# A change to a kernel

A Trainium2 kernel in Tile. Each change is traced through the code before it is run; then its result is given, and at the end why.

## The inputs

From the reference program:

~~~python
D_MODEL = 1024
BATCH = 1
SEQ = 512
DEPTH = 2
N_EVEN = (DEPTH + 1) // 2
N_ODD = DEPTH // 2
GLA_HEADS = 4
GLA_DV = D_MODEL // (2 * GLA_HEADS)
GLA_DK = GLA_DV // 2
GLA_RANK = 16
GLA_GATE_NORM = 16.0
GLA_CHUNK = 16
HGRN_HEADS = 4
HGRN_DV = D_MODEL // (2 * HGRN_HEADS)
HGRN_DK = HGRN_DV // 2
HGRN_CHUNK = 16
HGRN_MIN_F = 1e-20
RET_HEADS = 4
RET_DK = D_MODEL // (2 * RET_HEADS)
RET_DV = (3 * D_MODEL) // (4 * RET_HEADS)
RET_CHUNK = 64
ROPE_BASE = 10000.0
S5_WIDTH = D_MODEL // 4
S5_GROUP_CH = 16
S5_GROUPS = S5_WIDTH // S5_GROUP_CH
S5_STATE = 64
FFN_DIM = ((8 * D_MODEL // 3 + 255) // 256) * 256
CONV_WIDTH = 3
EPS = 1e-6
EVEN_COLS = (GLA_HEADS * GLA_DK, GLA_HEADS * GLA_DK, GLA_HEADS * GLA_DV, GLA_HEADS * GLA_DV, GLA_RANK, GLA_RANK,
             HGRN_HEADS * HGRN_DK, HGRN_HEADS * HGRN_DK, HGRN_HEADS * HGRN_DK, HGRN_HEADS * HGRN_DV, HGRN_HEADS * HGRN_DV)
EVEN_IN = sum(EVEN_COLS)
ODD_IN = sum(ODD_COLS)
F32 = jnp.float32
~~~

The reference program's inputs, by name, type and shape:

~~~text
x: float32 [1, 512, 1024]
mix_norm_g: float32 [2, 1024]
ffn_norm_g: float32 [2, 1024]
final_norm_g: float32 [1024]
w_in_even: float32 [1, 1024, 3360]
w_out_even: float32 [1, 1024, 1024]
gla_wa2: float32 [1, 2, 16, 256]
gla_ba: float32 [1, 2, 256]
gla_norm_g: float32 [1, 512]
hgrn_lb_logits: float32 [2, 1, 256]
hgrn_norm_g: float32 [1, 512]
w_in_odd: float32 [1, 1024, 2816]
w_out_odd: float32 [1, 1024, 1024]
ret_norm_g: float32 [1, 768]
s5_lam_re: float32 [1, 2, 16, 64]
s5_lam_im: float32 [1, 2, 16, 64]
s5_log_dt: float32 [1, 2, 16]
s5_b_re: float32 [1, 16, 64, 16]
s5_b_im: float32 [1, 16, 64, 16]
s5_c_re: float32 [1, 16, 16, 64]
s5_c_im: float32 [1, 16, 16, 64]
s5_d: float32 [1, 256]
s5_glu_w: float32 [1, 256, 256]
s5_glu_b: float32 [1, 256]
ffn_w_up: float32 [2, 1024, 5632]
ffn_conv_w: float32 [2, 3, 5632]
ffn_conv_b: float32 [2, 5632]
ffn_w_down: float32 [2, 2816, 1024]
~~~

## The kernel

This version passes the check below. Parts that the changes do not touch are left out, as marked.

~~~python
import math
from contextlib import ExitStack
import numpy as np
import concourse.bass as bass
import concourse.tile as tile
from concourse import mybir
from concourse.masks import make_identity
F32 = mybir.dt.float32
F32R = mybir.dt.float32r
I32 = mybir.dt.int32
AF = mybir.ActivationFunctionType
ALU = mybir.AluOpType
PSUM = bass.MemoryType.PSUM
S = 512
D = 1024
KD = D // 128
FF = 2816
MF = FF // 128
EPS = 1e-6
S5PAD = 48
W = {
# ... lines 22 to 36 left out
class Sched:
# ... lines 38 to 46 left out
    def chain(self, gen, wait=0.0):
        c = {"gen": gen, "t": self.now + wait, "cond": None, "done": False}
        self.chains.append(c)
        return c
    def prefetch(self):
        n = 0
        for j in self.jobs:
            for i, l in enumerate(j["loads"] if j else ()):
# ... lines 55 to 59 left out
    def step(self):
# ... lines 61 to 76 left out
        try:
            self.block = next(g)
# ... lines 79 to 82 left out
    def advance(self, c):
        try:
            v = next(c["gen"])
# ... lines 86 to 113 left out
class Net:
    def __init__(self, ctx, tc, I, out):
        self.tc, self.nc, self.I, self.out = tc, tc.nc, I, out
        nc = self.nc
        self.sch = Sched(self.chunk, 3)
# ... lines 119 to 121 left out
        self.small = ctx.enter_context(tc.tile_pool(name="small", bufs=1))
        self.small.tile([128, 48], F32, tag="pad1", name="pad1", bufs=1)
        self.dram = ctx.enter_context(
            tc.tile_pool(name="dram", bufs=1, space=bass.MemoryType.DRAM))
        self.ident = self.ctile([128, 128], "ident")
# ... lines 127 to 139 left out
    def stile(self, shape, tag, name, bufs=1):
        return self.small.tile(shape, F32, tag=tag, name=name, bufs=bufs)
# ... lines 142 to 146 left out
    def load_split(self, raw, shape, name):
# ... lines 148 to 152 left out
        eng = nc.vector
# ... lines 154 to 158 left out
    def mm(self, ps, a, b, start=True, stop=True, cost=None):
        self.nc.tensor.matmul(ps, a, b, start=start, stop=stop)
        r = b.dtype == F32R
        one = max(b.free_size() * (0.4167 if r else 0.8333) + 2.5, a.free_size() * 0.8333)
        self.sch.now += cost or one * (1 if r else 2)
# ... lines 164 to 167 left out
    def xmm(self, ps, ch, ks=range(KD)):
        for k in ks:
            self.mm3(ps, (ch[0][:, k, :], ch[1][:, k, :]), (self.xh[k], self.xl[k]),
                     k == 0, k == KD - 1)
            yield
    def norm_start(self, which, name):
        self.nw, self.nn, self.rbc, self.later = which, name, None, []
        self.xh, self.xl = [None] * KD, [None] * KD
        self.acc = self.actp.tile([128, S], F32, tag="nacc", name=f"nacc_{name}", bufs=1)
    def norm_sq(self, k, x):
# ... lines 178 to 180 left out
        else:
            sq = self.actp.tile([128, S], F32, tag="nsq", name=f"nsq_{self.nn}{k}", bufs=2)
            nc.scalar.activation(sq, x, AF.Square)
            eng = nc.vector if k == KD - 1 else nc.gpsimd
# ... lines 185 to 193 left out
        nc.scalar.activation(hi, x, AF.Copy, scale=g)
# ... lines 195 to 215 left out
    def norm_end(self, new_ps, wait=2800.0):
        col = self.colsum_rstd(self.acc, D, new_ps("cs_" + self.nn), self.nn)
        yield wait
        ps = new_ps("bc_" + self.nn)
# ... lines 220 to 222 left out
        self.rcol, self.rbc, self.rps = col, bc, ps
        for fn in self.later:
            fn()
    def scaled(self, fn):
        if self.rbc is None:
            self.later.append(fn)
        else:
            fn()
    def ffn(self, L, env, x, nxt, side=None, tail=None):
        tc, nc = self.tc, self.nc
        with ExitStack() as st:
            fp = st.enter_context(tc.tile_pool(name=f"ffn{L}", bufs=1, reuse_waits="tile"))
            pu = st.enter_context(
                tc.tile_pool(name=f"pu{L}", bufs=1, space=PSUM, reuse_waits="tile"))
            fq = st.enter_context(tc.tile_pool(name=f"ffu{L}", bufs=1, reuse_waits="tile"))
# ... lines 238 to 246 left out
            def up_evac(m, pss):
                cs = []
                for half in range(2):
                    j = m + MF * half
                    u = upad[(2 * m + half) % 4]
                    nc.vector.tensor_tensor(
                        out=u[:, 1 : S + 1], in0=pss[half], in1=self.rbc, op=ALU.mult)
                    c = fq.tile([128, S], F32, tag=f"c{half}", name=f"c{L}_{m}_{half}", bufs=2)
                    cw = self.convp[:, L, j, :]
                    nc.scalar.activation(
                        c, u[:, 1 : S + 1], AF.Identity, scale=cw[:, 1:2], bias=cw[:, 3:4])
                    for tap, o in ((0, 0), (2, 2)):
                        nc.vector.scalar_tensor_tensor(
                            out=c, in0=u[:, o : o + S], scalar=cw[:, tap : tap + 1], in1=c,
                            op0=ALU.mult, op1=ALU.add)
                    cs.append(c)
                sa = fq.tile([128, S], F32, tag="sa", name=f"sa{L}_{m}", bufs=2)
                nc.scalar.activation(sa, cs[0], AF.Silu)
                g = fq.tile([128, S], F32, tag="g", name=f"g{L}_{m}", bufs=2)
                nc.vector.tensor_tensor(out=g, in0=sa, in1=cs[1], op=ALU.mult)
                h = fp.tile([128, S], F32R, tag="gh", name=f"gh{L}_{m}", bufs=9)
                l = fp.tile([128, S], F32R, tag="gl", name=f"gl{L}_{m}", bufs=9)
                nc.scalar.activation(h, g, AF.Copy)
                nc.vector.tensor_tensor(out=l, in0=g, in1=h.bitcast(F32), op=ALU.subtract)
                gh[m], gl[m] = h, l
            def up(m, half, ch):
                ps = new_ps("up", f"pu{L}_{m}_{half}", 4)
                yield from self.xmm(ps, ch)
                pss[m, half] = ps
                if half:
                    pair = [pss.pop((m, h)) for h in range(2)]
                    self.scaled(lambda: up_evac(m, pair))
            def down(r, ks, *chs):
                ms = ROUNDS[r]
                late = len(ms) - (len(ks) > 1)
                pd = [new_ps("dn", f"pd{L}_{r}_{k}", 3) for k in ks]
                for part in (range(late), range(late, len(ms))):
                    for ch, ps in zip(chs, pd):
                        for i in part:
                            self.mm3(ps, (ch[0][:, i, :], ch[1][:, i, :]), (gh[ms[i]], gl[ms[i]]),
                                     i == 0, i == len(ms) - 1)
                            yield
                for k, ps in zip(ks, pd):
                    nc.vector.tensor_tensor(out=x[k], in0=ps, in1=x[k], op=ALU.add)
                    if r == len(ROUNDS) - 1:
                        nxt(k, x[k])
            def last(ks, *chs):
                ms = ROUNDS[-1]
                pd = [new_ps("dn", f"pl{L}_{k}", 3) for k in ks]
                for half in range(2):
                    c = slice(256 * half, 256 * half + 256)
                    for k, ch, ps in zip(ks, chs, pd):
                        for i, m in enumerate(ms):
                            self.mm3(ps[:, c], (ch[0][:, i, :], ch[1][:, i, :]),
                                     (gh[m][:, c], gl[m][:, c]), i == 0, i == len(ms) - 1)
                            yield
                        nc.vector.tensor_tensor(
                            out=x[k][:, c], in0=ps[:, c], in1=x[k][:, c], op=ALU.add)
                        tail(k, half, lambda n: new_ps("up", n, 4))
            pss = {}
            env.update(up=up, down=down, last=last)
            self.sch.chain(self.norm_end(lambda n: new_ps("sm", n, 1), W[f"f{L}_bc"]), W[f"f{L}_cs"])
            if side:
                self.sch.chain(side(lambda shape, n: pu.tile(
                    shape, F32, tag="sm", name=n, bufs=1)), 10000.0)
            self.sch.run()
    def ffn_jobs(self, L):
        env, J = {}, self.sch.job
        def up(m):
            for half in range(2):
                J(lambda ch, m=m, half=half: env["up"](m, half, ch),
                  [(self.I[f"w_up{L}"][m, half], (KD, 128), f"u{L}_{m}_{half}")])
        done = -1
        for r, ms in enumerate(ROUNDS):
            upto = min(ms[-1] + 1, MF - 1)
            for m in range(done + 1, upto + 1):
                up(m)
            done = upto
            groups = [[k] for k in range(KD)]
            if r == len(ROUNDS) - 1:
                groups[0:2] = [[0, 1]]
                if L:
                    groups[-3:] = [[5, 6, 7]]
            for ks in groups:
                J(lambda *chs, r=r, ks=ks: env["down"](r, ks, *chs) if len(ks) < 3 else env["last"](ks, *chs),
                  [(self.I[f"w_down{L}_{r}"][k], (len(ms), 128), f"d{L}_{r}_{k}") for k in ks])
        self.sch.barrier()
        return env
    def even(self):
        tc, nc, I = self.tc, self.nc, self.I
        V, G = nc.vector, nc.gpsimd
# ... lines 338 to 345 stand in the diff
            return pe.tile([128, S], F32, tag="pj", name=name, bufs=2)
        def hd_ps(shape, name):
            return pe.tile(shape, F32, tag="hd", name=name, bufs=3)
# ... lines 349 to 367 stand in the diff
        lb = self.stile([128, 4], "lb", "lb")
        oml = self.stile([128, 4], "oml", "oml")
        V.tensor_tensor(out=lb, in0=lbl, in1=lbl, op=ALU.subtract)
        nc.scalar.activation(lb, lb, AF.Exp)
        V.reciprocal(oml, lb)
        V.tensor_tensor(out=lb, in0=lb, in1=oml, op=ALU.mult)
        V.tensor_tensor(out=lb, in0=lb, in1=lb, op=ALU.subtract)
        V.tensor_scalar(out=oml, in0=lb, scalar1=-1.0, scalar2=1.0, op0=ALU.mult, op1=ALU.add)
        P, AS, VV, O, RG, Y = {}, {}, {}, {}, {}, {}
        lr = et([32, S], "r", "lr", 2)
# ... lines 378 to 384 stand in the diff
            for k in range(KD):
                self.mm3(ps[0:32], (ch[0][:, k, :], ch[1][:, k, :]), (self.xh[k], self.xl[k]),
                         k == 0, k == KD - 1)
# ... lines 388 to 516 stand in the diff
            self.sch.chain(attend(p), W[f"at{p}"])
        def j_v(g, s4, *chs):
            if chs:
                VV[g] = chs
            ps = pj_ps(f"v{g}_{s4}")
            sl = slice(128 * s4, 128 * s4 + 128)
            for k in range(KD):
                c = VV[g][k // 2]
                self.mm3(ps, (self.xh[k][:, sl], self.xl[k][:, sl]),
                         (c[0][:, k % 2, :], c[1][:, k % 2, :]), k == 0, k == KD - 1)
                yield
            v = self.actp.tile([128, S], F32, tag="xres", name=f"v{g}_{s4}", bufs=KD)
            nc.scalar.activation(v, ps, AF.Copy, scale=self.rcol[:, s4 : s4 + 1])
            VV[g, s4] = v
        def attend(p):
# ... lines 532 to 564 stand in the diff
            for e in range(2):
                u = 2 * p + e
                ps = hd_ps([128, 4, 128], f"o{u}")
# ... lines 568 to 574 stand in the diff
                V.tensor_reduce(out=ss, in_=sq, axis=mybir.AxisListType.X, op=ALU.add)
                col = self.rstd(ss, 128, 4, f"o{u}")
                o = et([128, 4, 128], "o", f"o{u}", 2)
                V.tensor_tensor(
                    out=o, in0=ps, in1=col.unsqueeze(2).to_broadcast([128, 4, 128]), op=ALU.mult)
                rest.append((u, o))
            att.add(p)
            for u, o in rest:
                yield W[f"cs{p}"]
                pt = sm_ps(f"oT{u}")
                for J in range(4):
                    nc.tensor.transpose(pt[:, 128 * J : 128 * J + 128], o[:, J, :], self.ident)
                    self.sch.now += 109
                o = o.rearrange("p a b -> p (a b)")
                if u not in RG:
                    nc.scalar.activation(o, pt, AF.Copy)
                    pt = o
                O[u] = (pt, o)
                finish(u)
        def j_gate(u, ch):
            ps = pj_ps(f"p_g{u}")
            yield from self.xmm(ps, ch)
            r = et([128, S], "r", f"r{u}", 2)
            V.tensor_tensor(out=r, in0=ps, in1=self.rbc, op=ALU.mult)
            nc.scalar.activation(r, r, AF.Silu)
            RG[u] = r
            finish(u)
        def finish(u):
            if u not in O or u not in RG:
                return
            (pt, o), r = O[u], RG[u]
            V.scalar_tensor_tensor(
                out=o, in0=pt, scalar=gn[:, u : u + 1], in1=r, op0=ALU.mult, op1=ALU.mult)
            if u < 4:
                hi = et([128, S], "yh", f"yh{u}", 4, F32R)
                lo = et([128, S], "yl", f"yl{u}", 4, F32R)
            else:
                hi = self.actp.tile([128, S], F32R, tag="xh", name=f"yh{u}", bufs=KD)
                lo = self.actp.tile([128, S], F32R, tag="xl", name=f"yl{u}", bufs=KD)
            nc.scalar.activation(hi, o, AF.Copy)
            V.tensor_tensor(out=lo, in0=o, in1=hi.bitcast(F32), op=ALU.subtract)
            Y[u] = (hi, lo)
            fin.add(u)
        x = [None] * KD
        def j_out(ns, early, *chs):
            pss = []
            for i, n in enumerate(ns):
                xt = self.actp.tile([128, S], F32, tag="xres", name=f"x0_{n}", bufs=KD)
                nc.sync.dma_start(out=xt, in_=I["xT"][:, n, :])
                x[n] = xt
                pss.append(pj_ps(f"wo0_{n}") if i < 2 else
                           pe.tile([128, S], F32, tag="sc", name=f"wo0_{n}", bufs=2))
            order = [4, 5, 6, 7, 0, 1, 2, 3] if n == KD - 1 else list(range(KD))
            for ks in (order[:early], order[early:]):
                for ps, ch in zip(pss, chs):
                    for k in ks:
                        yield lambda k=k: k in Y
                        self.mm3(ps, (ch[0][:, k, :], ch[1][:, k, :]), Y[k],
                                 k == order[0], k == order[-1])
            for n, ps in zip(ns, pss):
                V.tensor_tensor(out=x[n], in0=ps, in1=x[n], op=ALU.add)
                if n == 0:
                    self.norm_start(1, "f0")
                self.norm_tile(n, x[n])
        J = self.sch.job
        J(j_lr, [(I["we_lr"], (KD, 32), "lr")])
        def jw(fn, args, src, name, cond=None):
            J(lambda ch: fn(*args, ch), [(src, (KD, 128), name)], cond)
        def jv(g):
            for s4 in range(4):
                J(lambda *c, s4=s4: j_v(g, s4, *c),
                  [(I["we_v"][g, i], (2, S), f"v{g}_{i}") for i in range(4)] if s4 == 0 else [])
# ... lines 647 to 658 stand in the diff
            {"v": jv, "g": jg, "h": jh}[o[0]](int(o[1]))
        for ns in ((0, 1, 2, 3), (4,), (5,), (6,), (7,)):
            J(lambda *c, ns=ns: j_out(ns, 6 if len(ns) > 1 else KD, *c),
              [(I["w_out0"][n], (KD, 128), f"wo0_{n}") for n in ns])
        self.sch.barrier()
        env = self.ffn_jobs(0)
        self.sch.chain(self.norm_end(sm_ps, W["m0_bc"]), W["m0_cs"])
        self.sch.run()
        st.close()
        return x, env
    def s5_params(self, new_ps):
        tc, nc, I = self.tc, self.nc, self.I
        V, G = nc.vector, nc.gpsimd
        sp = self.s5pool
        def T(shape, name, bufs=1, tag=None):
            return sp.tile(shape, F32, tag=tag or name, name=name, bufs=bufs)
        lam = T([128, 3, 16], "s5lam")
        tc.keep_in_program_order(nc.sync.dma_start(out=lam, in_=I["s5_lam"]))
        b = T([128, 2, 16, 16], "s5b", tag="s5zr")
        nc.sync.dma_start(out=b, in_=I["s5_b"])
        c = T([128, 2, 16, 16], "s5c")
        nc.sync.dma_start(out=c, in_=I["s5_c"])
        dsk = T([16, 16], "s5d")
        nc.sync.dma_start(out=dsk, in_=I["s5_d"])
        ec = T([128, 32], "s5e")
        T([128, S5PAD], "s5pad")
        G.memset(ec, float(np.e))
        tmp = T([128, 8, 32], "s5tmp")
        def tt(o, x, y, op, eng=V):
            ins = eng.tensor_tensor(out=o, in0=x, in1=y, op=op)
            if eng is G:
                tc.keep_in_program_order(ins)
        def cmul(o, x, y, t1, t2):
            for _ in spread(o, x, y, t1, t2, V, 0.0):
                pass
        def spread(o, x, y, t1, t2, eng, gap, conj=False):
            tt(t1, x[0], y[0], ALU.mult, eng)
            tt(t2, x[1], y[1], ALU.mult, eng)
            yield gap
            tt(o[0], t1, t2, ALU.add if conj else ALU.subtract, eng)
            tt(t1, x[0], y[1], ALU.mult, eng)
            yield gap
            tt(t2, x[1], y[0], ALU.mult, eng)
            tt(o[1], t1, t2, ALU.subtract if conj else ALU.add, eng)
            yield gap
        lr, li = lam[:, 0, :], lam[:, 1, :]
        tc.keep_in_program_order(
            V.tensor_scalar(out=lr, in0=lr, scalar1=-1e-4, scalar2=None, op0=ALU.min))
        dt = lam[:, 2, :]
        tt(dt, ec[:, 0:16], dt, ALU.pow, G)
        mag = T([128, 1, 16], "s5mag")
        tt(mag[:, 0, :], lr, dt, ALU.mult)
        tt(mag[:, 0, :], ec[:, 0:16], mag[:, 0, :], ALU.pow, G)
        rho8 = self.rho8
        r = T([128, 2, 16], "s5r")
        tc.keep_in_program_order(V.tensor_tensor(out=r[:, 0, :], in0=li, in1=dt, op=ALU.mult))
        V.tensor_scalar(out=r[:, 1, :], in0=r[:, 0, :], scalar1=8.0, scalar2=None, op0=ALU.mult)
        rf = r.rearrange("p a g -> p (a g)")
        t0, t1, t2, t3 = (tmp[:, j, :] for j in range(4))
        sn, cs = tmp[:, 4, :], tmp[:, 5, :]
# ... lines 719 to 723 left out
        V.tensor_scalar(out=t0, in0=rf, scalar1=float(1.0 / two_pi), scalar2=big, op0=ALU.mult, op1=ALU.add)
        V.tensor_scalar(out=t0, in0=t0, scalar1=-big, scalar2=None, op0=ALU.add)
        for cc in (c1, c2, c3):
            V.scalar_tensor_tensor(out=rf, in0=t0, scalar=-cc, in1=rf, op0=ALU.mult, op1=ALU.add)
        V.tensor_scalar(out=rf, in0=rf, scalar1=0.25, scalar2=None, op0=ALU.mult)
        tt(t0, rf, rf, ALU.mult)
        def poly(o, cf):
            V.tensor_scalar(out=o, in0=t0, scalar1=cf[-1], scalar2=cf[-2], op0=ALU.mult, op1=ALU.add)
            for q in cf[-3::-1]:
                tt(o, o, t0, ALU.mult)
                V.tensor_scalar(out=o, in0=o, scalar1=q, scalar2=None, op0=ALU.add)
        yield W["s5l"]
        poly(sn, [(-1.0) ** j / math.factorial(2 * j + 1) for j in range(6)])
        tt(sn, sn, rf, ALU.mult)
        yield W["s5l"]
        poly(cs, [(-1.0) ** j / math.factorial(2 * j) for j in range(7)])
        def norm1(cc, ss, t):
            tt(t, cc, cc, ALU.mult)
            w = tmp[:, 7, 0 : t.shape[-1]]
            tt(w, ss, ss, ALU.mult)
            tt(t, t, w, ALU.add)
            V.tensor_scalar(out=t, in0=t, scalar1=-0.5, scalar2=1.5, op0=ALU.mult, op1=ALU.add)
# ... lines 746 to 759 left out
        for _ in range(2):
# ... lines 761 to 776 left out
        V.tensor_scalar(out=nr, in0=ar, scalar1=-1.0, scalar2=None, op0=ALU.add)
# ... lines 778 to 813 left out
        for d in range(2):
            pp = slice(64 * d, 64 * d + 64)
            V.tensor_copy(bz[pp, :, :, 32 * d : 32 * d + 16], bb[pp])
        V.tensor_scalar(out=c[:, 1], in0=c[:, 1], scalar1=-1.0, scalar2=None, op0=ALU.mult)
# ... lines 818 to 836 left out
        for Q in range(4):
# ... lines 838 to 882 left out
    def odd(self, env):
        tc, nc, I = self.tc, self.nc, self.I
        V, G = nc.vector, nc.gpsimd
        st = ExitStack()
        op = st.enter_context(tc.tile_pool(name="odd", bufs=1, reuse_waits="tile"))
        po = st.enter_context(tc.tile_pool(name="po", bufs=1, space=PSUM, reuse_waits="tile"))
        def ot(shape, tag, name, bufs, dt=F32):
            return op.tile(shape, dt, tag=tag, name=name, bufs=bufs)
        def pj_ps(name):
            return po.tile([128, S], F32, tag="pj", name=name, bufs=2)
# ... lines 893 to 924 left out
        def s5():
# ... lines 926 to 1016 left out
            ch = [t.rearrange("p (i k w) -> p i k w", i=2, k=2) for t in split(raw, "gluw")]
# ... lines 1018 to 1071 left out
        def head(h):
# ... lines 1073 to 1075 left out
            A = []
            for J in range(4):
                sl = slice(128 * J, 128 * J + 128)
                ps = po.tile([128, S], F32, tag="sc", name=f"rs{h}_{J}", bufs=2)
# ... lines 1080 to 1149 left out
                           po.tile([128, S], F32, tag="sc", name=f"wo1_{n}", bufs=2))
# ... lines 1151 to 1169 left out
    def odd_jobs(self):
        env, I, J = {}, self.I, self.sch.job
        def jw(fn, args, src, name, cond=None):
            J(lambda ch: env[fn](*args, ch), [(src, (KD, 128), name)], cond)
# ... lines 1174 to 1197 left out
        for ns in ((0, 1, 2, 3), (4,), (5,), (6,), (7,)):
            J(lambda *c, ns=ns: env["out"](ns, 6 if len(ns) > 1 else KD, *c),
              [(I["w_out1"][n], (KD, 128), f"wo1_{n}") for n in ns])
        self.sch.barrier()
# ... lines 1202 to 1213 left out
    def start(self, acc2, sq2, warm):
        nc = self.nc
        for _ in range(10):
# ... lines 1217 to 1230 left out
        for k, x in enumerate(xs):
            if k % 2 == 0:
                self.norm_sq(k, x)
            else:
                t = acc2 if k == 1 else sq2
                nc.vector.tensor_tensor(out=t, in0=x, in1=x, op=ALU.mult)
                if k > 1:
                    nc.vector.tensor_tensor(out=acc2, in0=acc2, in1=sq2, op=ALU.add)
        nc.vector.tensor_tensor(out=self.acc, in0=self.acc, in1=acc2, op=ALU.add)
        return first, second
    def run(self):
# ... lines 1242 to 1250 left out
        with tc.tile_pool(name="s5p", bufs=1, reuse_waits="tile") as sp:
# ... lines 1252 to 1254 left out
        V, G = nc.vector, nc.gpsimd
        gain = lambda k: self.gains[:, 4, k : k + 1]
        def after1(k, xk):
# ... lines 1258 to 1261 left out
            nc.scalar.activation(xk, xk, AF.Copy, scale=gain(k))
        def tail(k, half, new_ps):
            c = slice(256 * half, 256 * half + 256)
            xk = x[k][:, c]
            sq = self.actp.tile([128, 256], F32, tag="nsq", name=f"nsq_fin{k}{half}", bufs=2)
            nc.scalar.activation(sq, xk, AF.Square)
            if k < KD - 1:
                V.tensor_tensor(out=self.acc[:, c], in0=self.acc[:, c], in1=sq, op=ALU.add)
                nc.scalar.activation(xk, xk, AF.Copy, scale=gain(k))
            else:
                self.sch.chain(finish(half, sq, new_ps), W["fin_cs"] * (1 - half))
        def finish(half, sq, new_ps):
            c = slice(256 * half, 256 * half + 256)
            ps = new_ps(f"cs_fin{half}")
            one = self.ones[:, 0:1]
            for i in range(2):
                p = slice(128 * i, 128 * i + 128)
                self.mm(ps[:, i : i + 1], self.acc[:, c][:, p], one, True, False)
                self.mm(ps[:, i : i + 1], sq[:, p], one, False, True)
            col = self.rstd(ps, D, 2, f"fin{half}")
            yield W["fin_bc"] * (1 - half)
            bc = new_ps(f"bc_fin{half}")
            self.rows(col, bc)
            bc = bc[:, 0:256]
            rb = self.actp.tile([128, 256], F32, tag="rstd", name=f"rstd_fin{half}", bufs=1)
            nc.scalar.activation(rb, bc, AF.Copy)
            V.scalar_tensor_tensor(
                out=x[7][:, c], in0=x[7][:, c], scalar=gain(7), in1=bc, op0=ALU.mult, op1=ALU.mult)
            for k in (4, 5, 6):
                G.tensor_tensor(out=x[k][:, c], in0=x[k][:, c], in1=rb, op=ALU.mult)
            for k in (0, 1, 2, 3):
                V.tensor_tensor(out=x[k][:, c], in0=x[k][:, c], in1=bc, op=ALU.mult)
            for i, k in enumerate((7, 0, 4, 1, 5, 2, 6, 3)):
                q = nc.scalar if half and i % 2 else nc.sync
# ... lines 1296 to 1298 left out
def layout(inp):
    f = np.ascontiguousarray
    a = {}
    col = lambda v: np.asarray(v).reshape(KD, 128).T
    a["gains"] = f(np.stack(
        [col(inp["mix_norm_g"][0]), col(inp["ffn_norm_g"][0]), col(inp["mix_norm_g"][1]),
         col(inp["ffn_norm_g"][1]), col(inp["final_norm_g"])], axis=1))
    cw = np.asarray(inp["ffn_conv_w"])
    cb = np.asarray(inp["ffn_conv_b"])
    cp = np.concatenate([cw, cb[:, None, :]], axis=1)
    a["convp"] = f(cp.reshape(2, 4, 44, 128).transpose(3, 0, 2, 1))
    a["xT"] = f(np.asarray(inp["x"])[0].T.reshape(KD, 128, S).transpose(1, 0, 2))
    for L in range(2):
        w = np.asarray(inp["ffn_w_up"][L]).reshape(KD, 128, 2, MF, 128)
        a[f"w_up{L}"] = f(w.transpose(3, 2, 1, 0, 4).reshape(MF, 2, 128, KD * 128))
        w = np.asarray(inp["ffn_w_down"][L]).reshape(MF, 128, 8, 128)
        for r, ms in enumerate(ROUNDS):
            a[f"w_down{L}_{r}"] = f(
                w[ms[0] : ms[-1] + 1].transpose(2, 1, 0, 3).reshape(8, 128, len(ms) * 128))
    w = np.asarray(inp["w_in_even"][0])
    cuts = np.cumsum([256, 256, 512, 512, 16, 16, 256, 256, 256, 512, 512])[:-1]
# ... lines 1320 to 1331 stand in the diff
    a["we_g"] = f(np.stack(
# ... lines 1333 to 1348 stand in the diff
    blk = lambda m, i: ntile(m[:, 128 * i : 128 * i + 128])
    a["wo_qk"] = f(np.stack([np.stack([blk(rq, h), blk(rk, h)]) for h in range(4)]))
    perm = np.arange(256).reshape(2, 8, 16).transpose(0, 2, 1).reshape(256)
    su = su[:, perm]
    a["wo_su"] = f(np.stack([blk(su, i) for i in range(2)]))
    a["wo_g"] = f(np.stack([blk(rg, i) for i in range(6)]))
    a["wo_v"] = f(rv.reshape(4, 2, 128, 2, 384).transpose(3, 0, 2, 1, 4).reshape(2, 4, 128, 768))
    wo = np.asarray(inp["w_out_odd"][0])
    wo = np.concatenate([wo[:768], wo[768:][perm]], axis=0)
    a["w_out1"] = f(np.stack([blk(wo, n) for n in range(KD)]))
    a["ret_gn"] = f(np.asarray(inp["ret_norm_g"][0]).reshape(6, 128).T)
    g = np.asarray(inp["s5_glu_w"][0])[perm][:, perm].reshape(2, 128, 2, 128)
    a["s5_glu_w"] = f(g.transpose(2, 1, 0, 3).reshape(2, 128, 256))
    a["s5_glu_b"] = f(np.asarray(inp["s5_glu_b"][0])[perm].reshape(2, 128).T)
    lam = [np.asarray(inp[n][0]).transpose(0, 2, 1).reshape(128, 16) for n in ("s5_lam_re", "s5_lam_im")]
    ldt = np.broadcast_to(np.asarray(inp["s5_log_dt"][0])[:, None, :], (2, 64, 16)).reshape(128, 16)
    a["s5_lam"] = f(np.stack(lam + [ldt], axis=1))
    dup = lambda m: np.concatenate([m, m], axis=0)
    a["s5_b"] = f(dup(np.stack(
        [np.asarray(inp[n][0]).transpose(1, 0, 2) for n in ("s5_b_re", "s5_b_im")], axis=1)))
    a["s5_c"] = f(dup(np.stack(
        [np.asarray(inp[n][0]).transpose(2, 0, 1) for n in ("s5_c_re", "s5_c_im")], axis=1)))
    a["s5_d"] = f(np.asarray(inp["s5_d"][0]).reshape(16, 16).T)
    a.update(tables())
    return a
def tables():
    t = {}
    inv = np.float32(10000.0) ** (-np.arange(64, dtype=np.float32) / np.float32(64))
    ang = np.arange(S, dtype=np.float32)[:, None] * inv[None, :].astype(np.float32)
    cos, sin = np.cos(ang).T, np.sin(ang).T
    t["rope"] = np.ascontiguousarray(np.stack(
        [np.concatenate([cos, cos]), np.concatenate([sin, -sin])], axis=1).astype(np.float32))
    d = np.arange(896)[None, :] - 384 - np.arange(128)[:, None]
    out = []
    for h in range(4):
        lf, lb = np.log1p(-(2.0 ** (-5.0 - h))), np.log1p(-(2.0 ** (-5.5 - h)))
        m = np.where(d >= 0, np.exp(lf * np.maximum(d, 0)), 0.0)
        m = m + np.where(d <= 0, np.exp(lb * np.maximum(-d, 0)), 0.0)
# ... lines 1387 to 1389 left out
def kernel(**inputs):
    import concourse.bacc as bacc
    from concourse.bass_utils import run_bass_kernel_spmd
# ... lines 1393 to 1404 left out
    return np.ascontiguousarray(got.transpose(1, 0, 2).reshape(D, S).T[None])
~~~

## The check

Each version is built for the chip and then run in the instruction-level simulator with its race detector on. The run must end, and the outputs must be finite and agree with the reference within bounds. A version can fail by a data race, a semaphore race, a deadlock, NaN or inf, wrong values, a read of memory that it has not written, or a refusal by the build. The simulator fills memory that was never written with NaN and refuses most reads of bytes that still belong to an earlier tile. Tile gives a tile its slot at its first write; tiles of one tag take their slots in the order in which the code first writes them, while other ready work may be reordered; a deadlock over slots is found when the kernel is built.

## Change 1, to the kernel above

~~~diff
--- before.py
+++ after.py
@@ -338,8 +338,9 @@
         st = ExitStack()
         ep = st.enter_context(tc.tile_pool(name="even", bufs=1, reuse_waits="tile"))
         pe = st.enter_context(tc.tile_pool(name="pe", bufs=1, space=PSUM, reuse_waits="tile"))
-        LV = [1, 2, 4, 8, 16]
+        LV = [1, 2, 4, 8, 16, 32]
         S2 = 2 * S
+        KW, AW = S2 + 128, S2 + 8
         def et(shape, tag, name, bufs, dt=F32):
             return ep.tile(shape, dt, tag=tag, name=name, bufs=bufs)
         def pj_ps(name):
@@ -349,19 +350,16 @@
         def sm_ps(name):
             return pe.tile([128, S], F32, tag="sm", name=name, bufs=1)
         em = st.enter_context(tc.tile_pool(name="evenm", bufs=1, reuse_waits="tile"))
-        masks = em.tile([128, 5, 32], I32, tag="masks", name="masks", bufs=1)
+        masks = em.tile([128, 6, 64], I32, tag="masks", name="masks", bufs=1)
         ba = self.stile([128, 4], "ba", "ba")
         gn = self.stile([128, 8], "gn", "gn")
         wa = et([32, 4, 128], "wa", "wa", 1)
         G.memset(wa, 0.0)
         lbl = self.stile([128, 4], "lbl", "lbl")
-        qz = [et([128, S2], f"qz{i}", f"qz{i}", 1) for i in range(5)]
-        for i, t in enumerate(qz):
-            (V if i % 2 else G).memset(t, 0.0)
         first = self.start(et([128, S], "o", "acc2", 2), et([128, S], "o", "sq2", 2), sm_ps("warm"))
         for d in range(2):
             nc.sync.dma_start(
-                out=wa[16 * d : 16 * d + 16, :, 64 * d : 64 * d + 64], in_=I["gla_wa2"][d])
+                out=wa[16 * d : 16 * d + 16, d::2, :], in_=I["gla_wa2"][d])
         for t, n in ((ba, "gla_ba"), (lbl, "hgrn_lb"), (masks, "masks"), (gn, "even_gn"),
                      (self.convp, "convp")):
             nc.sync.dma_start(out=t, in_=I[n])
@@ -378,7 +376,7 @@
         att, emitted, fin = set(), set(), set()
         def pair(p):
             if p not in P:
-                P[p] = [et([128, 2, S], n, f"{n}{p}", 2) for n in "qka"]
+                P[p] = [et([128, w], n, f"{n}{p}", 2) for n, w in (("q", S2), ("k", KW), ("a", AW))]
             return P[p]
         def j_lr(ch):
             ps = hd_ps([128, S], "p_lr")
@@ -388,129 +386,131 @@
                 yield
             self.scaled(lambda: V.tensor_tensor(
                 out=lr, in0=ps[0:32], in1=self.rbc[0:32], op=ALU.mult))
-        def j_qk(u, ch):
-            ps = pj_ps(f"p_qk{u}") if u < 2 else hd_ps([128, S], f"p_qk{u}")
+        def dirs(x):
+            return x[:, 0:S2].rearrange("p (d s) -> p d s", d=2)
+        def j_q(p, ch):
+            ps = pj_ps(f"p_q{p}")
             yield from self.xmm(ps, ch)
-            self.scaled(lambda: self.sch.chain(prep_gla(u, ps)))
-        def prep_gla(u, ps):
-            p, e = divmod(u, 2)
-            q, k, a = pair(p)
-            rbc = self.rbc
-            V.tensor_tensor(out=q[0:64, e], in0=ps[0:64], in1=rbc[0:64], op=ALU.mult)
-            V.scalar_tensor_tensor(
-                out=k[0:64, e], in0=ps[64:128], scalar=0.125, in1=rbc[64:128],
-                op0=ALU.mult, op1=ALU.mult)
-            V.tensor_tensor(out=q[64:128, e], in0=ps[0:64], in1=rbc[0:64], op=ALU.mult)
-            V.scalar_tensor_tensor(
-                out=k[64:128, e], in0=ps[64:128], scalar=0.125, in1=rbc[64:128],
-                op0=ALU.mult, op1=ALU.mult)
-            pz = hd_ps([128, S], f"z{u}")
-            self.mm(pz, wa[:, u, :], lr)
-            b = ba[:, u : u + 1]
-            t = et([128, S], "e", f"e{u}", 2)
-            nc.scalar.activation(t, pz, AF.Abs, bias=b)
-            V.tensor_scalar(
-                out=a[:, e], in0=pz, scalar1=b, scalar2=0.0, op0=ALU.add, op1=ALU.min)
-            nc.scalar.activation(t, t, AF.Exp, scale=-1.0)
-            nc.scalar.activation(t, t, AF.Ln, bias=1.0)
-            V.tensor_tensor(out=a[:, e], in0=a[:, e], in1=t, op=ALU.subtract)
-            if e:
-                nc.scalar.activation(a, a, AF.Exp, scale=1.0 / 16.0)
-                self.sch.chain(scores(p), W[f"sc{p}"])
+            q = dirs(pair(p)[0])
+            def evac():
+                V.tensor_tensor(out=q[:, 0], in0=ps, in1=self.rbc, op=ALU.mult)
+                nc.scalar.activation(q[:, 1], q[:, 0], AF.Copy)
+            self.scaled(evac)
+        def j_k(p, ch):
+            ps = pj_ps(f"p_k{p}") if p == 0 else hd_ps([128, S], f"p_k{p}")
+            yield from self.xmm(ps, ch)
+            k = dirs(pair(p)[1])
+            def evac():
+                V.scalar_tensor_tensor(
+                    out=k[:, 0], in0=ps, scalar=0.125, in1=self.rbc, op0=ALU.mult, op1=ALU.mult)
+                nc.scalar.activation(k[:, 1], k[:, 0], AF.Copy)
+                self.sch.chain(gates(p))
+            self.scaled(evac)
+        def gates(p):
+            af = pair(p)[2]
+            a = dirs(af)
+            for d in range(2):
+                i = 2 * p + d
+                pz = hd_ps([128, S], f"z{i}")
+                self.mm(pz, wa[:, i, :], lr)
+                b = ba[:, i : i + 1]
+                t = et([128, S], "e", f"e{i}", 2)
+                nc.scalar.activation(t, pz, AF.Abs, bias=b)
+                V.tensor_scalar(
+                    out=a[:, d], in0=pz, scalar1=b, scalar2=0.0, op0=ALU.add, op1=ALU.min)
+                nc.scalar.activation(t, t, AF.Exp, scale=-1.0)
+                nc.scalar.activation(t, t, AF.Ln, bias=1.0)
+                V.tensor_tensor(out=a[:, d], in0=a[:, d], in1=t, op=ALU.subtract)
+            nc.scalar.activation(af[:, 0:S2], af[:, 0:S2], AF.Exp, scale=1.0 / 16.0)
+            self.sch.chain(scores(p), W[f"sc{p}"])
             return
             yield
         def j_hq(p, ch):
             ps = pj_ps(f"p_hq{p}")
             yield from self.xmm(ps, ch)
-            q, k, a = pair(p)
+            q = dirs(pair(p)[0])
             tmp = et([128, S], "e", f"hq{p}", 2)
             V.tensor_tensor(out=tmp, in0=ps, in1=self.rbc, op=ALU.mult)
-            for e in range(2):
-                for o in (0, 64):
-                    nc.scalar.activation(q[o : o + 64, e], tmp[64 * e : 64 * e + 64], AF.Silu)
-        def j_hz(p, e, ch):
-            hh = 2 * (p - 2) + e
-            ps = pj_ps(f"p_hz{hh}")
+            for d in range(2):
+                nc.scalar.activation(q[:, d], tmp, AF.Silu)
+        def j_hz(p, d, ch):
+            i = 2 * (p - 2) + d
+            ps = pj_ps(f"p_hz{i}")
             yield from self.xmm(ps, ch)
-            q, k, a = pair(p)
-            z = et([128, S], "e", f"hz{hh}", 2)
+            q, k, a = (dirs(x) for x in pair(p))
+            z = et([128, S], "e", f"hz{i}", 2)
             V.tensor_tensor(out=z, in0=ps, in1=self.rbc, op=ALU.mult)
-            nc.scalar.activation(a[:, e], z, AF.Sigmoid)
-            nc.scalar.activation(k[:, e], z, AF.Sigmoid, scale=-1.0)
-            om = oml[:, hh : hh + 1]
-            V.tensor_scalar(out=a[:, e], in0=a[:, e], scalar1=om, scalar2=lb[:, hh : hh + 1],
+            nc.scalar.activation(a[:, d], z, AF.Sigmoid)
+            nc.scalar.activation(k[:, d], z, AF.Sigmoid, scale=-1.0)
+            om = oml[:, i : i + 1]
+            V.tensor_scalar(out=a[:, d], in0=a[:, d], scalar1=om, scalar2=lb[:, i : i + 1],
                             op0=ALU.mult, op1=ALU.add)
-            V.tensor_scalar(out=k[:, e], in0=k[:, e], scalar1=om, scalar2=None, op0=ALU.mult)
-            V.tensor_scalar(out=a[:, e], in0=a[:, e], scalar1=1e-20, scalar2=None, op0=ALU.max)
-            if e:
+            V.tensor_scalar(out=k[:, d], in0=k[:, d], scalar1=om, scalar2=None, op0=ALU.mult)
+            V.tensor_scalar(out=a[:, d], in0=a[:, d], scalar1=1e-20, scalar2=None, op0=ALU.max)
+            if d:
                 self.sch.chain(scores(p), W[f"sc{p}"])
+        def left_right(x, nb, h):
+            x = x[:, 0 : (2 * nb + 2) * h].rearrange("p (d m h) -> p d m h", d=2, h=h)
+            return x[:, :, 0:nb:2, :]
+        def right_left(x, nb, h):
+            x = x[:, h : (2 * nb - 1) * h].rearrange("p (d m h) -> p d m h", d=2, h=h)
+            return x[:, :, 0:nb-1:2, :]
         def scores(p):
             yield (lambda: p < 2 or p - 2 in att), 0.0
-            q, k, a = (x.rearrange("p u s -> p (u s)") for x in P[p])
-            t = et([128, S], f"t{p % 2}", f"t{p}", 1)
-            s = et([128, 8, 32], f"s{p % 2}", f"s{p}", 1)
+            q, k, a = P[p]
+            t = et([128, S + 8], f"t{p % 2}", f"t{p}", 1)
+            s = et([128, 8, 64], f"s{p % 2}", f"s{p}", 1)
             A = et([128, 8, 128], "A", f"A{p}", 2)
-            def small(rhs, i):
-                ps = pe.tile([128, 8, 32], F32, tag="sc", name=f"sc{p}_{i}", bufs=2)
-                for J in range(8):
-                    for b in range(4):
-                        c = slice(128 * J + 32 * b, 128 * J + 32 * b + 32)
-                        self.mm(ps[32 * b : 32 * b + 32, J, :], k[:, c], rhs[:, c], cost=34)
+            def products(name, h):
+                ps = pe.tile([128, 8, 64], F32, tag="sc", name=name, bufs=2)
+                for J in range(4):
+                    for d in range(2):
+                        for b in range(2):
+                            for e in range(2):
+                                r = slice(64 * e, 64 * e + 64)
+                                o = S * d + 128 * J + 64 * b
+                                out = ps[64 * b : 64 * b + 64, 4 * e + J, :]
+                                st, w = k[r, o : o + 64], q[r, o : o + 64]
+                                if h == 64:
+                                    if b == d:
+                                        o += 64 - 128 * d
+                                        self.mm(out, st, q[r, o : o + 64], cost=60)
+                                elif h == 0:
+                                    self.mm(out, st, w, d == 0, d == 1, cost=50)
+                                else:
+                                    half = lambda v: v.rearrange(
+                                        "p (n two h) -> p n two h", two=2, h=h)[:, :, 1 - d, :]
+                                    self.mm(half(out), st, half(w), cost=25)
                 return ps
-            psd = small(q, "d")
-            V.tensor_tensor(out=q, in0=q, in1=a, op=ALU.mult)
+            psd = products(f"sc_d{p}", 0)
+            V.tensor_tensor(out=q, in0=q, in1=a[:, 0:S2], op=ALU.mult)
             T, h = a, 1
             while h <= 64:
-                n = S2 // (2 * h)
-                q3 = q.rearrange("p (n two h) -> p n two h", two=2, h=h)
-                k3 = k.rearrange("p (n two h) -> p n two h", two=2, h=h)
-                if h <= 16:
+                nb = S // h
+                n = nb // 2
+                if h == 1:
+                    nc.scalar.activation(s, psd, AF.Copy)
+                yield W[f"lv{p}_0"] if h == 1 else W[f"lv{p}"]
+                ps = products(f"sc{p}_{h}" if h < 64 else f"L{p}", h)
+                for x, half, tt in (
+                        (right_left(q, nb, h), right_left, left_right(T, nb, 1)),
+                        (left_right(k, nb, h), left_right, right_left(T, nb, 1))):
+                    V.tensor_tensor(
+                        out=x, in0=x, in1=tt.to_broadcast([128, 2, n, h]), op=ALU.mult)
+                nT = (t if h in (1, 4, 16) else a) if h < 64 else self.stile([128, 8], "t128", f"t128_{p}", 2)
+                t2 = T[:, 0 : 4 * n].rearrange("p (n two) -> p n two", two=2)
+                V.tensor_tensor(out=nT[:, 0 : 2 * n], in0=t2[:, :, 0], in1=t2[:, :, 1], op=ALU.mult)
+                l, r = slice(0, 64), slice(64, 128)
+                if h <= 32:
                     i = LV.index(h)
-                    if p:
-                        yield (lambda: (p - 1, h) in emitted), 0.0
-                    z3 = qz[i].rearrange("p (n two h) -> p n two h", two=2, h=h)
-                    nc.scalar.activation(z3[0:64, :, 1, :], q3[0:64, :, 1, :], AF.Copy)
-                    nc.scalar.activation(z3[64:128, :, 0, :], q3[64:128, :, 0, :], AF.Copy)
-                if h == 1:
-                    V.tensor_copy(s, psd)
-                yield W[f"lv{p}_0"] if h == 1 else W[f"lv{p}"]
-                if h <= 16:
-                    ps = small(qz[i], i)
+                    V.copy_predicated(
+                        out=s, mask=masks[:, i : i + 1, :].to_broadcast([128, 8, 64]), data=ps)
                 else:
-                    ps = pe.tile([128, 8, h], F32, tag="sc", name=f"L{p}_{h}", bufs=2)
-                    for J in range(8):
-                        for b in range(0, 128, 2 * h):
-                            l = slice(128 * J + b, 128 * J + b + h)
-                            r = slice(128 * J + b + h, 128 * J + b + 2 * h)
-                            self.mm(ps[b : b + h, J, :], k[0:64, l], q[0:64, r], cost=h * 1.2)
-                            self.mm(ps[b + h : b + 2 * h, J, :], k[64:128, r], q[64:128, l],
-                                    cost=h * 1.2)
-                emitted.add((p, h))
-                t2 = T.rearrange("p (n two) -> p n two", two=2)
-                tl, tr = t2[:, :, 0:1], t2[:, :, 1:2]
-                def upd(eng, x3, p0, half, tt):
-                    pp = slice(p0, p0 + 64)
-                    eng.tensor_tensor(
-                        out=x3[pp, :, half, :], in0=x3[pp, :, half, :],
-                        in1=tt[pp].to_broadcast([64, n, h]), op=ALU.mult)
-                upd(V, q3, 0, 1, tl)
-                upd(V, q3, 64, 0, tr)
-                upd(G, k3, 64, 1, tl)
-                upd(V, k3, 0, 0, tr)
-                nT = (t if h in (1, 4, 16) else a)[:, 0:n] if h < 64 else self.stile([128, 8], "t128", f"t128_{p}", 2)
-                V.tensor_tensor(out=nT, in0=t2[:, :, 0], in1=t2[:, :, 1], op=ALU.mult)
-                if h <= 16:
-                    V.copy_predicated(
-                        out=s, mask=masks[:, i : i + 1, :].to_broadcast([128, 8, 32]), data=ps)
-                else:
-                    for b in range(0, 128, 2 * h):
-                        l, r = slice(b, b + h), slice(b + h, b + 2 * h)
-                        nc.scalar.activation(A[l, :, r], ps[l], AF.Copy)
-                        nc.scalar.activation(A[r, :, l], ps[r], AF.Copy)
-                if h == 16:
-                    for b in range(0, 128, 32):
-                        c = slice(b, b + 32)
-                        V.tensor_copy(A[c, :, c], s[c])
+                    nc.scalar.activation(A[l, :, r], ps[l], AF.Copy)
+                    nc.scalar.activation(A[r, :, l], ps[r], AF.Copy)
+                if h == 32:
+                    nc.scalar.activation(A[l, :, l], s[l], AF.Copy)
+                    nc.scalar.activation(A[r, :, r], s[r], AF.Copy)
                 T = nT
                 h *= 2
             AS[p] = (A, T)
@@ -532,33 +532,34 @@
             g = p // 2
             yield (lambda: (g, 3) in VV), 0.0
             A, T = AS[p]
-            f, b = slice(0, 64), slice(64, 128)
-            Q = [P[p][0][:, e] for e in range(2)]
+            Q, K = (dirs(x) for x in P[p][0:2])
             hv = [slice(128 * (u % 4), 128 * (u % 4) + 128) for u in (2 * p, 2 * p + 1)]
+            heads = [slice(64 * e, 64 * e + 64) for e in range(2)]
+            steps = ((0, 1, 2), (3, 2, 1))
             kTs, Sis = [], []
-            for e in range(2):
-                k = P[p][1][:, e]
-                pk = hd_ps([128, 4, 128], f"kT{p}{e}")
-                for J in range(4):
-                    nc.tensor.transpose(pk[:, J, :], k[:, 128 * J : 128 * J + 128], self.ident)
+            for d in range(2):
+                pk = hd_ps([128, 4, 128], f"kT{p}{d}")
+                for J in steps[d]:
+                    nc.tensor.transpose(pk[:, J, :], K[:, d, 128 * J : 128 * J + 128], self.ident)
                     self.sch.now += 107
-                kT = et([128, 4, 128], "kT", f"kT{p}{e}", 2)
-                nc.scalar.activation(kT, pk, AF.Copy)
+                kT = et([128, 4, 128], "kT", f"kT{p}{d}", 2)
+                c = slice(d, d + 3)
+                nc.scalar.activation(kT[:, c], pk[:, c], AF.Copy)
                 kTs.append(kT)
             yield W[f"dS{p}"]
-            for e in range(2):
-                dS = hd_ps([128, 4, 128], f"dS{p}{e}")
-                for J in range(4):
-                    self.mm(dS[:, J, :], kTs[e][:, J, :], VV[g, J][:, hv[e]])
-                Si = et([128, 4, 128], "Si", f"Si{p}{e}", 2)
-                G.memset(Si[f, 0, :], 0.0)
-                G.memset(Si[b, 3, :], 0.0)
-                V.tensor_copy(Si[f, 1, :], dS[f, 0, :])
-                V.tensor_copy(Si[b, 2, :], dS[b, 3, :])
-                for pp, o, i, c in ((f, 2, 1, 1), (b, 1, 2, 2), (f, 3, 2, 2), (b, 0, 1, 1)):
+            for d in range(2):
+                dS = hd_ps([128, 4, 128], f"dS{p}{d}")
+                for J in steps[d]:
+                    for e in range(2):
+                        self.mm(dS[heads[e], J, :], kTs[d][:, J, heads[e]], VV[g, J][:, hv[e]])
+                Si = et([128, 4, 128], "Si", f"Si{p}{d}", 2)
+                up = 1 - 2 * d
+                c = steps[d][0]
+                V.tensor_copy(Si[:, c + up, :], dS[:, c, :])
+                for c in steps[d][1:]:
                     V.scalar_tensor_tensor(
-                        out=Si[pp, o, :], in0=Si[pp, i, :], scalar=T[pp, 4 * e + c : 4 * e + c + 1],
-                        in1=dS[pp, c, :], op0=ALU.mult, op1=ALU.add)
+                        out=Si[:, c + up, :], in0=Si[:, c, :], scalar=T[:, 4 * d + c : 4 * d + c + 1],
+                        in1=dS[:, c, :], op0=ALU.mult, op1=ALU.add)
                 Sis.append(Si)
             yield (lambda: p == 0 or (2 * p - 1 in fin and 2 * p - 2 in fin)), W[f"o{p}"]
             rest = []
@@ -568,7 +569,9 @@
                 for J in range(4):
                     c = slice(128 * J, 128 * J + 128)
                     self.mm(ps[:, J, :], A[:, 4 * e + J, :], VV[g, J][:, hv[e]], True, False)
-                    self.mm(ps[:, J, :], Q[e][:, c], Sis[e][:, J, :], False, True)
+                    ds = [d for d in range(2) if J != 3 * d]
+                    for d in ds:
+                        self.mm(ps[:, J, :], Q[heads[e], d, c], Sis[d][heads[e], J, :], False, d == ds[-1])
                 sq = self.actp.tile([128, 4, 128], F32, tag="nsq", name=f"osq{u}", bufs=2)
                 nc.scalar.activation(sq, ps, AF.Square)
                 ss = self.stile([128, 4], "ss", f"ss{u}", 2)
@@ -647,12 +650,12 @@
         def jh(p):
             o = 4 + 3 * (p - 2)
             jw(j_hq, (p,), I["we_qk"][o], f"hq{p}", lambda: p - 2 in att)
-            for e in range(2):
-                jw(j_hz, (p, e), I["we_qk"][o + 1 + e], f"hz{p}{e}")
+            for d in range(2):
+                jw(j_hz, (p, d), I["we_qk"][o + 1 + d], f"hz{p}{d}")
         def jg(u):
             jw(j_gate, (u,), I["we_g"][u], f"g{u}", lambda: u < 2 or u - 2 in fin)
-        for u in range(4):
-            jw(j_qk, (u,), I["we_qk"][u], f"qk{u}")
+        for i in range(4):
+            jw(j_k if i % 2 else j_q, (i // 2,), I["we_qk"][i], f"qk{i}")
         for i, ch in enumerate(first):
             self.sch.jobs[i]["got"].append(ch)
         for o in "v0 g0 g1 v1 h2 g2 g3 h3 g4 g5 g6 g7".split():
@@ -1320,12 +1323,10 @@
     gq, gk, gv, gr, gf, gb, hq, zf, zb, hi, hg = np.split(w, cuts, axis=1)
     def ntile(c):
         return c.reshape(KD, 128, c.shape[1]).transpose(1, 0, 2).reshape(128, -1)
-    hd = lambda m, h: m[:, 64 * h : 64 * h + 64]
-    pair = lambda m, n, h: np.concatenate([hd(m, h), hd(n, h)], axis=1)
+    pair = lambda m, p: m[:, 128 * p : 128 * p + 128]
     a["we_lr"] = f(ntile(np.concatenate([gf, gb], axis=1)))
-    qk = [pair(gq, gk, h) for h in range(4)]
-    for p in (0, 2):
-        qk += [hq[:, 64 * p : 64 * p + 128], pair(zf, zb, p), pair(zf, zb, p + 1)]
+    qk = [pair(m, p) for p in range(2) for m in (gq, gk)]
+    qk += [pair(m, p) for p in range(2) for m in (hq, zf, zb)]
     a["we_qk"] = f(np.stack([ntile(c) for c in qk]))
     vv = lambda m: m.reshape(4, 2, 128, S).transpose(0, 2, 1, 3).reshape(4, 128, 2 * S)
     a["we_v"] = f(np.stack([vv(gv), vv(hi)]))
@@ -1333,16 +1334,16 @@
         [ntile(m[:, 128 * h : 128 * h + 128]) for m in (gr, hg) for h in range(4)]))
     a["w_out0"] = f(np.stack(
         [ntile(np.asarray(inp["w_out_even"][0])[:, 128 * n : 128 * n + 128]) for n in range(KD)]))
-    a["gla_wa2"] = f(np.asarray(inp["gla_wa2"][0]).reshape(2, 16, 4, 64))
-    fb = lambda v: f(np.asarray(v).reshape(2, 4, 64).transpose(0, 2, 1).reshape(128, 4))
+    a["gla_wa2"] = f(np.asarray(inp["gla_wa2"][0]).reshape(2, 16, 2, 128))
+    fb = lambda v: f(np.asarray(v).reshape(2, 2, 128).transpose(2, 1, 0).reshape(128, 4))
     a["gla_ba"] = fb(inp["gla_ba"][0])
     a["hgrn_lb"] = fb(np.asarray(inp["hgrn_lb_logits"])[:, 0])
     a["even_gn"] = f(np.concatenate(
         [np.asarray(inp["gla_norm_g"][0]), np.asarray(inp["hgrn_norm_g"][0])]).reshape(8, 128).T)
-    j = np.arange(128)[:, None] % 32
-    i = np.arange(32)[None, :]
+    j = np.arange(128)[:, None] % 64
+    i = np.arange(64)[None, :]
     a["masks"] = f(np.stack(
-        [((j // (2 * h)) == (i // (2 * h))) & ((j // h) != (i // h)) for h in (1, 2, 4, 8, 16)],
+        [((j // (2 * h)) == (i // (2 * h))) & ((j // h) != (i // h)) for h in (1, 2, 4, 8, 16, 32)],
         axis=1).astype(np.int32))
     w = np.asarray(inp["w_in_odd"][0])
     rq, rk, rv, rg, su = np.split(w, np.cumsum([512, 512, 768, 768, 256])[:-1], axis=1)
~~~

### Trace

1. The diff in order.
 - `LV` gains 32, and `KW, AW` become 1152 and 1032. `masks` becomes [128,6,64]. The five `qz` tiles and their memsets go.
 - The `wa` load goes to slots `d::2`. `pair` makes q [128,1024], k [128,1152], a [128,1032].
 - `j_qk`/`prep_gla` become `j_q`, `j_k` and `gates`. `j_hq`/`j_hz` index by direction. Partitions now hold head e and the free axis holds direction d.
 - `small` becomes `products`, with `sc` tiles [128,8,64]. `left_right`/`right_left` drive the decay updates. `s` becomes [128,8,64] and `t` [128,520].
 - `attend` uses `kT`, `dS`, `Si` per direction, without memsets.
 - The host layouts of `we_qk`, `gla_wa2`, biases and masks change.

2. Space. Removing `qz` frees 5 × 4096 = 20480 bytes per partition. Growth is 896 for masks, 2048 for two `s`, 64 for two `t`, 1024 for k and 64 for a, so SBUF shrinks. An `sc` tile is 8·64·4 = 2048 bytes, exactly one PSUM bank, and its tag already holds [128,512] tiles.

3. Host layout. `gla_wa2[d]` is [16,2,128] and `wa[..., d::2, :]` selects slots d and d+2, also [16,2,128], so slot i = 2p+d holds pair p, direction d. The other 16 rows stay zero from the memset. `fb` gives column 2p+d. `we_qk[0..3]` is gq0, gk0, gq1, gk1, matching `j_k if i % 2 else j_q`. Then come hq, zf, zb per pair, matching `o = 4 + 3 * (p - 2)`.

4. Do the skewed views leave their tiles or touch unwritten bytes? For `left_right(k, nb, h)` at h=64, nb=8: the slice ends at 18·64 = 1152 = `KW`, m=9, d=1 starts at 576, and blocks 0,2,4,6 end at 576+448 = 1024. The last written byte is not passed. At h=1 on `a`: the slice ends at 1026 ≤ 1032, and d=1 reads 513, 515, …, 1023. At h=2 on `t`: 514 ≤ 520. `right_left` at h=64 slices 64:960, m=7, d=0 from 64 and d=1 from 512, four blocks each. Both stay in written data.

5. Are the decay factors the right ones? q right for d=0 takes T left, and q left for d=1 takes T right. k takes the complement. These match the old `upd` calls. T goes a → t → a → t → a → t → a → `t128`, so no update reads the buffer it writes, and `t128` ends with 2n = 8 columns indexed 4d+J.

6. Off-diagonal levels. At h=1..32 each product uses the default start and stop. d=0 writes the right halves of the 64 query columns and d=1 the left halves, so all 512 columns are written before `copy_predicated` reads them. At h=64 with b=d=0, `o` moves +64 to the right queries. With b=d=1 it moves −64 to the left ones. `A[l,:,r]` and `A[r,:,l]` read exactly those. Nothing accumulates here, so clearing bits elsewhere in the bank leaves the data intact.

7. The diagonal level, h=0, does accumulate: `self.mm(out, st, w, d == 0, d == 1, cost=50)`. Does d=1 add to d=0? Loop order is J, d, b, e. For J=0:
 - d=0,b=0,e=0: start, ps[0:64, 0, :], columns 0..63, quadrants 0 and 1.
 - d=0,b=0,e=1: start, ps[0:64, 4, :], columns 256..319, same bank and quadrants.
 - d=0,b=1,e=0 and e=1: the same pair in quadrants 2 and 3.
 - d=1,b=0,e=0: no start, columns 0..63.
 - d=1,b=0,e=1: no start, columns 256..319.
 The Trainium skill, PSUM page, says a first matmul clears the written bits of the whole 2 KiB bank on every quadrant it writes, and a later matmul without it overwrites where the bit is clear. The second start therefore clears the bits of columns 0..63 in quadrants 0 and 1. The d=1,e=0 matmul finds them clear and overwrites. The forward product of head e=0 is lost. Head e=1 still has its bits set, so it adds correctly.

8. Does anything later repair or hide that? J=3 runs the same pattern on columns 192..255 and 448..511. `nc.scalar.activation(s, psd, AF.Copy)` copies the bank. The masks demand `(j // h) != (i // h)`, so i=j is never replaced at any level, and `s` reaches `A[l, :, l]` and `A[r, :, r]` with the faulty diagonal. For GLA the diagonal should be q·k forward plus q·k backward, two equal terms since direction 1 is a copy. Head e=0 keeps one. For HGRN the forward gate term vanishes. All four J blocks and every pair are affected, and `attend` multiplies that diagonal by v. The values stay finite.

9. A second doubt in `products`: e=0 takes operand partitions 0..63 and e=1 takes 64..127, so two row tiles write the same bank and quadrants back to back. The Trainium skill's PSUM page names two row tiles in one bank × quadrant as a collision on the chip. The old two-row-tile code kept the two in different quadrants. Whether the check's simulator reports this is not shown by the printed lines. It remains a possible fault, not closed.

10. `attend`. For d=0 the steps 0,1,2 fill `kT[:, 0:3]`. For d=1 the steps 3,2,1 fill `kT[:, 1:4]`. `Si` d=0 gets slots 1,2,3 and d=1 gets 2,1,0. `ds` drops d=0 at J=0 and d=1 at J=3, the only unwritten slots, so the missing memsets do no harm. Each J finishes its accumulation before the next start in that bank, unlike step 7.

11. Slots. `pj` has 2 buffers and now takes q0, k0, q1. q1 waits for q0's `evac`, which needs only the norm chain. `hd` has 3 buffers and takes lr, k1 and two `z` per GLA pair. The waits in `W` and `Sched` are left out, but no cycle appears in the printed lines.

12. Weighing. By the PSUM page, the overwritten forward diagonal follows from the loop order on every schedule and yields finite, clearly different outputs. The row-tile collision is a possible earlier report and ranks second. The forecast is wrong values.

Verdict before the run: it gives wrong values (chance of passing: 10 in 100).

### Result

The version failed with a data race.

~~~text
PsumBankConflict: PSUM bank conflict (core 0): PE WRITE(sc_d0_430) and the earlier PE WRITE(sc_d0_430) both use PSUM bank 6, partitions 0-31, and nothing orders them: the earlier instruction is PE instruction #123 and engine PE is only synchronized with PE instructions through #90. PSUM collision: two Tensor Engine matmuls from different row tiles (stationary operands at SBUF partitions 0 and 64, tiling mode 64x64) write the same PSUM bank quadrant (partitions 0-63 and 0-63) without ordering. The PE array runs different row tiles of one tiling mode concurrently; on trn2 this is NRT error 1004 (PSUM_COLLISION) at 4 or more fp32 columns per matmul and silently wrong sums at 1-2 columns.
Prior Instruction I-431 :  PE Matmult wait:S[DVE_49]>=32 out=[dt.float32@sc_d0_430_set:[[512, 64], [1, 64]]] in=[dt.float32@q0_315_set:[[1024, 64], [1, 64]], dt.float32@k0_316_set:[[1152, 64], [1, 64]]] start_tensor_calc=True stop_tensor_calc=False tile_size=(64, 64) tile_position=(0, 0) 
Current Instruction I-432 :  PE Matmult out=[dt.float32@sc_d0_430_set+256:[[512, 64], [1, 64]]] in=[dt.float32@q0_315_set+65536:[[1024, 64], [1, 64]], dt.float32@k0_316_set+73728:[[1152, 64], [1, 64]]] start_tensor_calc=True stop_tensor_calc=False tile_size=(64, 64) tile_position=(64, 0) 
~~~

## Trying a fix

Step 9 found this fault: I-431 and I-432 are the e=0 and e=1 products of sc_d0, row tiles 0 and 64, both in bank 6. Separate PSUM tiles per head cure it, and also the bit clearing of step 7.

~~~diff
--- before.py
+++ after.py
@@ -463,5 +463,5 @@
             A = et([128, 8, 128], "A", f"A{p}", 2)
             def products(name, h):
-                ps = pe.tile([128, 8, 64], F32, tag="sc", name=name, bufs=2)
+                ps = [pe.tile([128, 4, 64], F32, tag="sc", name=f"{name}_{e}", bufs=2) for e in range(2)]
                 for J in range(4):
                     for d in range(2):
@@ -470,5 +470,5 @@
                                 r = slice(64 * e, 64 * e + 64)
                                 o = S * d + 128 * J + 64 * b
-                                out = ps[64 * b : 64 * b + 64, 4 * e + J, :]
+                                out = ps[e][64 * b : 64 * b + 64, J, :]
                                 st, w = k[r, o : o + 64], q[r, o : o + 64]
                                 if h == 64:
@@ -490,5 +490,6 @@
                 n = nb // 2
                 if h == 1:
-                    nc.scalar.activation(s, psd, AF.Copy)
+                    for e in range(2):
+                        nc.scalar.activation(s[:, 4 * e : 4 * e + 4, :], psd[e], AF.Copy)
                 yield W[f"lv{p}_0"] if h == 1 else W[f"lv{p}"]
                 ps = products(f"sc{p}_{h}" if h < 64 else f"L{p}", h)
@@ -502,11 +503,14 @@
                 V.tensor_tensor(out=nT[:, 0 : 2 * n], in0=t2[:, :, 0], in1=t2[:, :, 1], op=ALU.mult)
                 l, r = slice(0, 64), slice(64, 128)
-                if h <= 32:
-                    i = LV.index(h)
-                    V.copy_predicated(
-                        out=s, mask=masks[:, i : i + 1, :].to_broadcast([128, 8, 64]), data=ps)
-                else:
-                    nc.scalar.activation(A[l, :, r], ps[l], AF.Copy)
-                    nc.scalar.activation(A[r, :, l], ps[r], AF.Copy)
+                for e in range(2):
+                    u = slice(4 * e, 4 * e + 4)
+                    if h <= 32:
+                        i = LV.index(h)
+                        V.copy_predicated(
+                            out=s[:, u, :], mask=masks[:, i : i + 1, :].to_broadcast([128, 4, 64]),
+                            data=ps[e])
+                    else:
+                        nc.scalar.activation(A[l, u, r], ps[e][l], AF.Copy)
+                        nc.scalar.activation(A[r, u, l], ps[e][r], AF.Copy)
                 if h == 32:
                     nc.scalar.activation(A[l, :, l], s[l], AF.Copy)
~~~

Each bank now receives one row tile, and a reused slot waits for its reader. Within a head tile, d=1 adds before the next J clears bits, so the diagonal is whole. PSUM stays at 2 + 3 + 1 + 2 = 8 banks. Each product now takes both `sc` slots, which could deadlock against `wo0_2` or `wo0_3` if scores overlap `j_out`; all readers come before the next yield, so a pass is more likely. Chance of passing: 76 in 100.

The patched version passed the check.

The patch cures the collision at every level, since all products go through the two head tiles; the patched version was not run on a chip. The pass agrees with the mended diagonal of step 7, but no run isolates that second fault. The feared deadlock against `wo0_2` or `wo0_3` did not occur; most of `Sched` is left out, so the printed lines do not show whether `scores` and `j_out` overlap. Given up is the spare `sc` slot: one level's products can no longer fill it while the previous level's readers still hold theirs.

## Why change 1 failed

Different row tiles must not write one bank × quadrant at once, and disjoint columns do not help: the Trainium skill's PSUM page gives this rule. Before the change `small` contracted all 128 rows, one row tile, and levels 32 and 64 gave each row tile its own quadrants. A chip would be harmed by the failing version: the `sc_d` matmuls write 64 columns each, far above the error threshold.

The trace in hindsight. Step 9 found the pair but left it "a possible fault, not closed", and step 12 ranked it second, although the check says that it runs a race detector. The loop order and the slices `r`, `out` and `st` already showed the collision at the second matmul of `products`, before the d=1 matmul that step 7 needed.

Step 6 passed the levels without asking which row tiles they use; they have the same collision.

Step 7's second fault is sound by the PSUM page, but no run shows it, since the conflict stopped the check first. The patched version lacks it: each head has its own bank, and there the d=0 starts for b=0 and b=1 touch different quadrants before d=1 adds and before the next J starts.

To carry over. When matmuls contract over fewer than 128 partitions, as in the two 64-row halves here, list for each matmul the row tile from its stationary operand's partitions, its tiling mode, and the bank and quadrants of its output; matmuls of one tiling mode and different row tiles that nothing but queue order keeps apart, adjacent or not, need different banks or quadrants. Then check that no start falls in that bank and quadrant while another group there is unfinished.
